# A change to a kernel

A Trainium2 kernel in raw Bass. Each change is traced through the code before it is run; then its result is given, and at the end why.

## The inputs

From the reference program:

~~~python
D_MODEL = 1024
BATCH = 1
SEQ = 256
DEPTH = 2
CHUNK = 64
Q_BLOCK = 128
MEM_LEN = 256
BRANCH_W = D_MODEL // 2
HEAD_DIM = 64
D_RNN = BRANCH_W
RNN_BLOCKS = 8
RNN_BLOCK_W = D_RNN // RNN_BLOCKS
CONV_W = 4
RG_C = 8.0
DSA_HEADS = BRANCH_W // HEAD_DIM
DSA_LATENT = 128
IDX_HEADS = 8
IDX_DIM = 64
TOPK_MAX = 256
FOX_HEADS = BRANCH_W // HEAD_DIM
MEM_HEADS = 4
MEM_HEAD_DIM = 128
NUM_BUCKETS = 32
MAX_DISTANCE = 128
D_FF = 2816
N_BRANCH = 3
EPS = 1e-6
NEG = -1e30
IN_SPLITS = (D_RNN, D_RNN,
             DSA_HEADS * HEAD_DIM, DSA_LATENT, IDX_HEADS * IDX_DIM, IDX_DIM, IDX_HEADS,
             FOX_HEADS * HEAD_DIM, FOX_HEADS * HEAD_DIM, FOX_HEADS * HEAD_DIM, FOX_HEADS,
             D_MODEL, D_MODEL, D_MODEL)
D_IN = sum(IN_SPLITS)
kernel_name = 'hybrid_chunk_causal_rglru_dsa_fox_block'
~~~

The reference program's inputs, by name, type and shape:

~~~text
x: float32 [1, 256, 1024]
mem: float32 [1, 256, 1024]
ffn1_norm: float32 [2, 1024]
ffn1_w_gu: float32 [2, 1024, 5632]
ffn1_w_down: float32 [2, 2816, 1024]
mix_norm: float32 [2, 1024]
w_in: float32 [2, 1024, 6864]
conv_w: float32 [2, 4, 512]
conv_b: float32 [2, 512]
rg_wa: float32 [2, 8, 64, 64]
rg_ba: float32 [2, 512]
rg_wx: float32 [2, 8, 64, 64]
rg_bx: float32 [2, 512]
rg_lambda: float32 [2, 512]
kv_norm: float32 [2, 128]
w_uk: float32 [2, 8, 64, 128]
w_uv: float32 [2, 8, 128, 64]
forget_bias: float32 [2, 8]
w_branch: float32 [2, 3, 512, 1024]
w_out: float32 [2, 1024, 1024]
xattn_norm: float32 [2, 1024]
mem_norm: float32 [2, 1024]
w_mq: float32 [2, 1024, 512]
w_mkv: float32 [2, 1024, 1024]
w_mo: float32 [2, 512, 1024]
ffn2_norm: float32 [2, 1024]
ffn2_w_gu: float32 [2, 1024, 5632]
ffn2_w_down: float32 [2, 2816, 1024]
t5_bias: float32 [32, 8]
final_norm: float32 [1024]
~~~

## The kernel

This version passes the check below. Parts that the changes do not touch are left out, as marked.

~~~python
from contextlib import ExitStack
import numpy as np
import concourse.bass as bass
from concourse import mybir
F32 = mybir.dt.float32
F32R = mybir.dt.float32r
ACT = mybir.ActivationFunctionType
ALU = mybir.AluOpType
AX_X = mybir.AxisListType.X
P = 128
SEQ = 256
D = 1024
KT = D // P
TT = SEQ // P
DEPTH = 2
D_FF = 2816
FT = D_FF // P
PAIRS = FT // 2
BW = 512
BT = BW // P
HD = 64
LAT = 128
HEADS = 8
CHUNK = 64
TOPK = SEQ // 4
CONV_W = 4
BUCKETS = 32
EPS = 1e-6
NEG = -1e30
TAKEN = -3e38
RG_C = 8.0
UC = 2048
HALF = UC // 2
RING = 3
# ... lines 35 to 38 left out
for _name, _w in (("xr", BW), ("gr", BW), ("qb", BW), ("ckv", LAT), ("qi", BW), ("ki", HD), ("wi", HEADS),
# ... lines 40 to 45 stand in the diff
        11: "gc2", 13: "gc3", 14: "bc1", 16: "gb0", 17: "gb1"}
# ... lines 47 to 56 left out
        self.uses = [0, 0, 0, 0]
        self.job_of = {}
        self.sum_no = {}
        self.last_sums = []
        self.turn = 0
        for st, n in (("ffn1", 0), ("ffn2", 3)):
# ... lines 63 to 82 left out
    def sum(self, name, last):
        if last:
            self.last_sums.append(name)
        else:
            self.sum_no[name] = len(self.sum_no)
# ... lines 88 to 157 left out
PLAN = Plan()
UNITS = len(PLAN.units)
ROUNDS = UNITS // RING
JOBS = len(PLAN.jobs)
# ... lines 162 to 175 left out
def block_kernel(nc, t, out):
    ctx = ExitStack()
    with ctx:
        place = {}
        floor = 16512
        def at(name, shape, dtype=F32, over=None, skip=0):
            nbytes = 4 * int(np.prod(shape[1:]))
            if over is None:
                start = at.top
                at.top += (nbytes + 31) // 32 * 32
            else:
                start = place[over] + skip
            place[name] = start
            return nc.alloc_sbuf_tensor_at(name, shape, dtype, offset=start)
        at.top = floor
        raw = at("raw", [P, RING, UC])
        w_hi = at("w_hi", [P, RING, UC], F32R)
        w_lo = at("w_lo", [P, RING, UC], F32R)
# ... lines 194 to 211 stand in the diff
        o_hi = [at(f"o_hi{i}", [P, BT, SEQ], F32R) for i in range(1)]
# ... lines 213 to 236 left out
        ql = at("ql", [P, 2, 2, P])
# ... lines 238 to 244 left out
        tab = at("tab", [HEADS, BUCKETS], over="gate", skip=2048)
        gains_in = at("gains_in", [80, P], over="lg")
        chan_in = at("chan_in", [64, P], over="lg", skip=512)
# ... lines 248 to 253 stand in the diff
        wx = at("wx", [P, BT, P])
        gains = at("gains", [P, 5, DEPTH, KT])
# ... lines 256 to 267 stand in the diff
        mx = at("mx", [P, 2, 2])
# ... lines 269 to 272 left out
        work = ctx.enter_context(nc.psum_tensor("work", [P, 4, 512], F32))
        acc = ctx.enter_context(nc.psum_tensor("acc", [P, TT, D], F32))
        brow_dram = nc.dram_tensor("brow_dram", (HEADS, P, SEQ + P), F32)
        cum_dram = nc.dram_tensor("cum_dram", (HEADS, SEQ), F32)
        def sem(name):
            return ctx.enter_context(nc.semaphore(name))
# ... lines 279 to 284 left out
        bank_free = [sem(f"bank_free{b}") for b in range(4)]
# ... lines 286 to 299 stand in the diff
        h_lo_ready = sem("h_lo_ready")
        gain_ready = sem("gain_ready")
# ... lines 302 to 308 stand in the diff
        xc_ready = sem("xc_ready")
# ... lines 310 to 328 left out
        mem_landed = sem("mem_landed")
# ... lines 330 to 340 left out
        def wait_free(eng, l, name):
            b = PLAN.bank[name]
            eng.wait_ge(bank_free[b], l * PLAN.uses[b] + PLAN.use[name] + 1)
# ... lines 344 to 346 left out
        def wait_jobs(eng, l, evacuated, free=None):
# ... lines 348 to 358 left out
        def ps2(name):
            return work[:, PLAN.bank[name], :].rearrange("p (a b) -> p a b", a=2)
# ... lines 361 to 364 left out
        def split_hi(eng, l, u, part, left, misc=False, pair=None):
            slot, turn, u0 = u
            if part == 0:
                if pair is not None:
                    eng.wait_ge(up_landed[slot], (l * (2 * PAIRS) + pair + 1) * 16)
                eng.wait_ge(landed[slot], (l * ROUNDS + turn + 1) * 16)
                if misc:
                    eng.wait_ge(misc_landed, l * 32 + 32)
                left()
            kind = "misc" if misc else None
            eng.activation(halves(w_hi, slot, kind, part), halves(raw, slot, kind, part), ACT.Copy)\
               .then_inc(hi_ready, 1)
        def split_lo(eng, l, u, part, left, misc=False, pair=None):
            slot, turn, u0 = u
            eng.wait_ge(hi_ready, l * (2 * UNITS) + u0 * 2 + part + 1)
            kind = "misc" if misc else None
            eng.tensor_tensor(halves(w_lo, slot, kind, part), halves(raw, slot, kind, part),
                              halves(w_hi, slot, kind, part).bitcast(F32), ALU.subtract).then_inc(lo_ready, 1)
        def wait_sum(eng, l, name, more=0):
# ... lines 384 to 390 stand in the diff
                wait_done(eng, l, PLAN.job_of[name])
# ... lines 392 to 397 left out
        def splits(eng, split, l, name):
            u = PLAN.units[name] + RING
            misc = u == PLAN.units["misc"]
            first = PLAN.units[("ffn2", 0, 0)]
            pair = PAIRS if u in (first, first + 1) else None
            for part in range(2):
                split(eng, l, (u % RING, u // RING, u), part, lambda: wait_left(eng, l, name), misc, pair)
        block = ctx.enter_context(nc.Block())
        @block.sync
        def _(sp):
# ... lines 408 to 436 left out
            def filler(l, name):
                which, j = name[:2], int(name[2])
                if which[0] == "b":
# ... lines 440 to 464 stand in the diff
                    for a in range(2):
                        sp.dma_start(dst_w[HD * a:HD * a + HD, :, HD * a:HD * a + HD], src[a])\
                          .then_inc(params_landed, 16)
# ... lines 468 to 486 left out
                for j in range(2):
# ... lines 488 to 494 stand in the diff
                sp.wait_ge(out_ready, tt + 1)
                sp.dma_start(out[0].rearrange("(a p) d -> p a d", p=P)[:, tt, :], final_out[:, tt, :])\
                  .then_inc(stored, 16)
# ... lines 498 to 507 stand in the diff
            g.affine_select(out=ident[:], in_=ident[:], compare_op=ALU.not_equal, fill=1.0, base=0,
                            pattern=[[-1, P]], channel_multiplier=1)
            g.affine_select(out=causal[:, P:SEQ], in_=causal[:, P:SEQ], compare_op=ALU.is_ge, fill=NEG, base=0,
                            pattern=[[-1, P]], channel_multiplier=1)
# ... lines 512 to 537 stand in the diff
                a.activation(dst[:, k, :], ps2(name)[:, k % 2, :], ACT.Copy, scale=gain[:, n, k:k + 1])\
# ... lines 539 to 546 left out
            def ffn(l, st):
# ... lines 548 to 557 left out
                def pair(i, last):
                    def nxt(c, part):
                        if not last:
                            def left():
                                if c < 2:
                                    a.wait_ge(job_done, l * JOBS + i * 2 + (PLAN.jobs[(st, 0)] + c + 1))
                                else:
# ... lines 565 to 571 stand in the diff
                    nxt(0, 0)
# ... lines 573 to 584 left out
            def filler(l, name):
                kind, j = name[:2], int(name[2])
                if kind[0] == "g" and kind != "gr":
# ... lines 588 to 592 left out
                    a.activation(gate[:, j % 2, :, :], ps2(name), ACT.Tanh, scale=0.5).then_inc(bank_of(name), 1)
                elif kind in ("qb", "qc", "kc"):
                    dst = {"qb": qb, "qc": qc, "kc": kc}[kind]
                    copy_out(l, name, dst[:, 2 * j:2 * j + 2, :])
# ... lines 597 to 622 stand in the diff
# ... lines 623 to 630 left out
                splits(a, split_hi, l, "misc")
# ... lines 632 to 644 stand in the diff
                    a.activation(lg[:, i % 2, :, 0:s_len], ps2(("dots", i))[:, :, 0:s_len], ACT.Relu)\
# ... lines 646 to 681 left out
                for s in range(STREAM + 3):
# ... lines 683 to 705 left out
                    if s < STREAM:
                        s_len = P * ((s % 8) // 4 + 1)
                        a.wait_ge(lg_ready, l * STREAM + s + 1)
                        for j in range(2):
                            e = a.activation(lg[:, s % 2, j, 0:s_len], lg[:, s % 2, j, 0:s_len], ACT.Exp,
                                             bias=nm[:, s % 2, j:j + 1], accum_out=sm[:, s % 2, j:j + 1])
                        e.then_inc(exp_ready, 1)
                    if 8 <= s + 1 < STREAM:
                        k = s + 1
# ... lines 715 to 726 stand in the diff
# ... lines 727 to 730 left out
                for j in range(4):
# ... lines 732 to 740 stand in the diff
# ... lines 741 to 744 left out
                for s in range(MEM_SLOTS + 2):
# ... lines 746 to 755 left out
                    if s < MEM_SLOTS:
                        a.wait_ge(mmax_ready, l * MEM_SLOTS + s + 1)
                        for j in range(2):
                            e = a.activation(lg[:, s % 2, j, :], ps2(("mqk", s))[:, j, :], ACT.Exp, scale=float(P) ** -0.5,
                                             bias=nm[:, s % 2, j:j + 1], accum_out=sm[:, s % 2, j:j + 1])
                        e.then_inc(bank_of(("mqk", s)), 1)
# ... lines 762 to 783 stand in the diff
                e = v.scalar_tensor_tensor(out=lo[:, k, :], in0=ps2(name)[:, k % 2, :], scalar=gain[:, n, k:k + 1],
# ... lines 785 to 787 left out
            def norm_los(l, n, order):
# ... lines 789 to 798 stand in the diff
                    v.tensor_tensor(h_f[:, c, :], h_s[:, c, :], work[:, c, SEQ:2 * SEQ], ALU.mult)\
                     .then_inc(bank_free[c], 1)
                def hidden_lo(i, c):
                    v.wait_ge(h_hi_ready, l * (2 * FT) + i * 2 + (FT * (st == "ffn2") + c + 1))
                    v.tensor_tensor(h_lo[:, c, :], h_f[:, c, :], h_hi[:, c, :].bitcast(F32), ALU.subtract)\
                     .then_inc(h_lo_ready, 1)
                def pair(i, last):
# ... lines 806 to 812 stand in the diff
# ... lines 813 to 824 left out
            def filler(l, name):
                kind, j = name[:2], int(name[2])
                if kind[0] == "b":
                    for half in range(2):
# ... lines 829 to 842 left out
                        if kind == "bb":
                            v.drain().then_inc(mrg_sum, 1)
# ... lines 845 to 896 stand in the diff
                v.memset(xr[:, :, 0:CONV_W - 1], 0.0)
                v.drain()
# ... lines 899 to 908 left out
                for i, name in enumerate(IDX_FILL):
# ... lines 910 to 913 left out
                    for j in range(2):
# ... lines 915 to 920 left out
                        v.drain()
                    if i % 4 == 3:
                        mask = chunked[:, SEQ - s_len:SEQ]
# ... lines 924 to 929 stand in the diff
                        v.tensor_scalar(f_z[:], ps("fT")[0:HEADS, 0:SEQ], fb[:, bass.ds(l, 1)], None, ALU.add)\
                         .then_inc(bank_of("fT"), 1)
                        v.drain().then_inc(fz_ready, 1)
# ... lines 933 to 967 left out
                for s in range(STREAM + 3):
# ... lines 969 to 1012 left out
                    if s < 8:
# ... lines 1014 to 1019 left out
                        if s % 4 == 3:
                            v.tensor_scalar(sc, sc, 0.5 * TAKEN, NEG, ALU.is_gt, ALU.mult)
                            v.drain()
                    if s < STREAM:
                        v.wait_ge(exp_ready, l * STREAM + s + 1)
                        v.reciprocal(ri[:, s % 2, :], sm[:, s % 2, :])
# ... lines 1026 to 1035 stand in the diff
                    if s in FILL:
# ... lines 1037 to 1039 left out
                for j in range(4):
                    v.wait_ge(mrg_hi_ready, l * 4 + j + 1)
# ... lines 1042 to 1052 stand in the diff
                for j in range(2):
                    splits(v, split_lo, l, f"mq{j}")
                for s in range(MEM_SLOTS + 2):
# ... lines 1056 to 1067 left out
                    if s < MEM_SLOTS:
                        wait_evac(v, l, ("mqk", s))
                        v.reciprocal(ri[:, s % 2, :], sm[:, s % 2, :])
                        v.drain()
                        lgs = lg[:, s % 2, :, :]
                        v.tensor_tensor(lgs, lgs, ri[:, s % 2, :].unsqueeze(2).to_broadcast([P, 2, SEQ]), ALU.mult)\
# ... lines 1074 to 1091 stand in the diff
        def _(pe):
# ... lines 1093 to 1108 stand in the diff
                    if k % (kn // 2) == 0:
# ... lines 1110 to 1139 left out
            def sum_unit(l, u, a_hi, a_lo, k0, first, last, kk_wait=None):
# ... lines 1141 to 1148 left out
                if last:
                    ready(l, u)
# ... lines 1151 to 1160 stand in the diff
                        if kk_wait:
                            kk_wait(kk)
# ... lines 1163 to 1205 left out
            for b in range(4):
# ... lines 1207 to 1222 stand in the diff
                wait_free(pe, l, "ki")
                columns(l, u, "ki", 0, P, ps("ki")[:, 0:SEQ], act_hi, act_lo, KT).then_inc(job_done, 1)
# ... lines 1225 to 1229 left out
                for i, name in enumerate(IDX_FILL):
# ... lines 1231 to 1237 left out
                    if i == 3:
# ... lines 1239 to 1242 left out
                        mm.then_inc(job_done, 1)
                        wait_free(pe, l, "fT")
                        for tt in range(TT):
                            mm = pe.transpose(ps("fT")[0:HEADS, tt * P:tt * P + P], nat[:, tt, NAT - HEADS:NAT], ident[:])
# ... lines 1247 to 1253 stand in the diff
                                mm = pe.matmul(ps2(("rg", m))[:, n, :], w[:, m, :], xc[:, m, :], start=True, stop=True)
                            mm.then_inc(job_done, 1)
# ... lines 1256 to 1263 left out
                for s in range(STREAM + 3):
# ... lines 1265 to 1308 left out
                    if 8 <= s + 1 < STREAM:
                        k = s + 1
                        blk, h, base, m = slot_of(k)
                        wait_jobs(pe, l, ["qb0", "qb1"], ("ql", k))
                        for j in range(2):
                            mm = pe.matmul(ps(("ql", k))[:, j * P:j * P + P], w_uk[base:base + HD, m + j, :],
# ... lines 1315 to 1322 stand in the diff
                    filler(l, name)
                for j in range(4):
                    sum_unit(l, unit(f"out{j}"), mrg_hi, mrg_lo, 2 * j, j == 0, j == 3,
# ... lines 1326 to 1333 stand in the diff
                    if 0 <= s - 1 < MEM_SLOTS:
# ... lines 1335 to 1351 left out
                    if s < MEM_SLOTS:
# ... lines 1353 to 1357 left out
                        mm.then_inc(job_done, 1)
                    if s < 2:
                        v_unit(l, f"mv{s}", mem_hi, mem_lo)
# ... lines 1361 to 1368 stand in the diff
        "rg_wx", "rg_bx", "rg_lambda", "kv_norm", "w_uk", "w_uv", "forget_bias", "w_branch", "w_out", "xattn_norm",
# ... lines 1370 to 1383 left out
~~~

## The check

Each version is built for the chip and then run in the instruction-level simulator with its race detector on. The run must end, and the outputs must be finite and agree with the reference within bounds. A version can fail by a data race, a semaphore race, a deadlock, NaN or inf, wrong values, a read of memory that it has not written, or a refusal by the build. The simulator fills memory that was never written with NaN and refuses most reads of bytes that still belong to an earlier tile.

## Change 1, to the kernel above

~~~diff
--- before.py
+++ after.py
@@ -40,6 +40,8 @@
                   ("qc", BW), ("kc", BW), ("vc", BW), ("f", HEADS), ("ga", D), ("gb", D), ("gc", D)):
     COL[_name] = _at
     _at += _w
+SUMS_OF = (4, 4, 2, 4, 4, 4)
+SSQ = sum(SUMS_OF)
 HEAD_PAIRS = ((0, 2), (1, 3), (4, 6), (5, 7))
 STREAM = 16
 FILL = {0: "ga0", 1: "ga1", 2: "ba0", 3: "ga2", 4: "ga3", 5: "ba1", 7: "gc0", 9: "gc1", 10: "bc0",
@@ -194,18 +196,19 @@
         x = at("x", [P, TT, D])
         act_hi = at("act_hi", [P, KT, SEQ], F32R)
         act_lo = at("act_lo", [P, KT, SEQ], F32R)
-        xn = at("xn", [P, TT, D])
-        rg_i = at("rg_i", [P, BT, SEQ], over="xn")
-        rg_a = at("rg_a", [P, BT, SEQ], over="xn", skip=4096)
-        fox_bias = at("fox_bias", [P, HEADS, SEQ], over="xn")
-        mrg_lo = at("mrg_lo", [P, KT, SEQ], F32R, over="xn")
+        junk = at("junk", [P, 2 * TT, 512], over="act_hi")
+        mem_x = at("mem_x", [P, TT, D])
+        rg_i = at("rg_i", [P, BT, SEQ], over="mem_x")
+        rg_a = at("rg_a", [P, BT, SEQ], over="mem_x", skip=4096)
+        fox_bias = at("fox_bias", [P, HEADS, SEQ], over="mem_x")
+        mrg_lo = at("mrg_lo", [P, KT, SEQ], F32R, over="mem_x")
         xr = at("xr", [P, BT, SEQ + CONV_W])
         gr = at("gr", [P, BT, SEQ])
         xc = at("xc", [P, BT, SEQ])
         rg_r = at("rg_r", [P, BT, SEQ])
         mem_hi = at("mem_hi", [P, KT, SEQ], F32R, over="xr")
         mem_lo = at("mem_lo", [P, KT, SEQ], F32R, over="xr", skip=8192)
-        mem_junk = at("mem_junk", [P, TT, D], over="xr")
+        mem_junk = at("mem_junk", [P, 2 * TT, 512], over="xr")
         merged = at("merged", [P, KT, SEQ])
         final_gain = at("final_gain", [P, D], over="merged")
         final_out = at("final_out", [P, TT, D], over="xr")
@@ -248,6 +251,7 @@
         causal = at("causal", [P, SEQ])
         chunked = at("chunked", [P, SEQ])
         ident = at("ident", [P, P])
+        diag = at("diag", [P, TT, P])
         w_uk = at("w_uk", [P, BT, LAT])
         w_uv = at("w_uv", [P, HEADS, HD])
         wa = at("wa", [P, BT, P])
@@ -256,12 +260,14 @@
         chan = at("chan", [P, 8, DEPTH, BT])
         gain = at("gain", [P, 5, KT])
         ch = at("ch", [P, 8, BT])
-        kvg = at("kvg", [P, DEPTH, LAT])
+        kvg = at("kvg", [P, LAT])
         fb = at("fb", [HEADS, DEPTH])
-        ssq = at("ssq", [P, TT])
+        ssq = at("ssq", [P, TT, 2])
         ms = at("ms", [P, TT])
         rstd = at("rstd", [P, TT])
-        minus_half = at("minus_half", [P, TT])
+        minus_half = at("minus_half", [P, 1])
+        one_lat = at("one_lat", [P, 1])
+        soft = at("soft", [P, BT])
         wi = at("wi", [P, TT, HEADS])
         cum = at("cum", [P, TT, HEADS])
         top8 = at("top8", [P, 8])
@@ -286,14 +292,12 @@
         job_done = sem("job_done")
         acc_done = sem("acc_done")
         x_ready = sem("x_ready")
-        x_in = sem("x_in")
+        x_in = [sem(f"x_in{tt}") for tt in range(TT)]
         gains_landed = sem("gains_landed")
         consts_landed = sem("consts_landed")
         params_landed = sem("params_landed")
         ssq_ready = sem("ssq_ready")
-        ms_ready = sem("ms_ready")
         rstd_ready = sem("rstd_ready")
-        xn_ready = sem("xn_ready")
         act_hi_ready = sem("act_hi_ready")
         silu_ready = sem("silu_ready")
         h_hi_ready = sem("h_hi_ready")
@@ -302,7 +306,7 @@
         consts_ready = sem("consts_ready")
         vec_ready = sem("vec_ready")
         setup_pe = sem("setup_pe")
-        setup_act = sem("setup_act")
+        soft_ready = sem("soft_ready")
         brow_ready = sem("brow_ready")
         brow_stored = sem("brow_stored")
         t5_landed = sem("t5_landed")
@@ -384,7 +388,7 @@
             eng.wait_ge(sum_used, l * PLAN.sums + more + PLAN.sum_no[name])
         def wait_left(eng, l, name):
             if name in PLAN.last_sums:
-                eng.wait_ge(acc_done, l * 8 + 2 * (PLAN.last_sums.index(name) + 1))
+                eng.wait_ge(acc_done, l * 16 + 4 * (PLAN.last_sums.index(name) + 1))
             elif name in PLAN.sum_no:
                 wait_sum(eng, l, name, 1)
             else:
@@ -440,25 +444,15 @@
                     branch(l, name, "abc".index(which[1]), j)
                 else:
                     w_in(l, name, COL[which] + 256 * j)
-            sp.dma_start(x[:], t["x"][0].rearrange("(a p) d -> p a d", p=P)).then_inc(x_in, 16)
-            for n, name in enumerate(("ffn1_norm", "mix_norm", "xattn_norm", "ffn2_norm", "mem_norm")):
-                sp.dma_start(gains_in[16 * n:16 * n + 16, :], t[name].rearrange("l (k p) -> (l k) p", p=P))\
-                  .then_inc(gains_landed, 16)
-            for n in range(CONV_W):
-                sp.dma_start(chan_in[8 * n:8 * n + 8, :], t["conv_w"][:, n, :].rearrange("l (k p) -> l k p", p=P))\
-                  .then_inc(gains_landed, 16)
-            for n, name in enumerate(("conv_b", "rg_ba", "rg_bx", "rg_lambda")):
-                sp.dma_start(chan_in[32 + 8 * n:40 + 8 * n, :], t[name].rearrange("l (k p) -> (l k) p", p=P))\
-                  .then_inc(gains_landed, 16)
-            for l in range(DEPTH):
-                sp.dma_start(kvg[:, l, :], t["kv_norm"][l:l + 1, :].partition_broadcast(P)).then_inc(consts_landed, 16)
-            sp.dma_start(fb[:], t["forget_bias"].rearrange("l h -> h l"), allow_slow_non_contiguous=True).then_inc(consts_landed, 16)
-            sp.dma_start(tab[:], t["t5_bias"].rearrange("b h -> h b"), allow_slow_non_contiguous=True).then_inc(consts_landed, 16)
+            for tt in range(TT):
+                sp.dma_start(x[:, tt, :], t["x"][0].rearrange("(a p) d -> p a d", p=P)[:, tt, :]).then_inc(x_in[tt], 16)
             with sp.Fori(0, DEPTH) as l:
                 ffn(l, "ffn1", t["ffn1_w_gu"], t["ffn1_w_down"])
                 sp.dma_start(w_uk[:], t["w_uk"][bass.ds(l, 1)].rearrange("o (m a) d c -> (a d) (o m) c", a=2))\
                   .then_inc(params_landed, 16)
                 sp.dma_start(w_uv[:], t["w_uv"][bass.ds(l, 1)].rearrange("o h c d -> c (o h) d"))\
+                  .then_inc(params_landed, 16)
+                sp.dma_start(kvg[:], t["kv_norm"][bass.ds(l, 1)].rearrange("o c -> (o c)").partition_broadcast(P))\
                   .then_inc(params_landed, 16)
                 for w, dst_w in ((t["rg_wa"], wa), (t["rg_wx"], wx)):
                     src = w[bass.ds(l, 1)].rearrange("o (m a) c d -> a c (o m) d", a=2)
@@ -488,7 +482,7 @@
                     u = unit(f"mo{j}")
                     load(l, u, cols(l, t["w_mo"], 0, D, 2 * j, 2), dst(u, 2))
                 ffn(l, "ffn2", t["ffn2_w_gu"], t["ffn2_w_down"])
-            sp.wait_ge(x_ready, 2 + 8 * (DEPTH - 1) + 6)
+            sp.wait_ge(x_ready, 4 + 16 * (DEPTH - 1) + 12)
             sp.dma_start(final_gain[:], t["final_norm"].rearrange("(o d) -> o d", o=1).partition_broadcast(P))\
               .then_inc(final_gain_landed, 16)
             for tt in range(TT):
@@ -498,10 +492,13 @@
             sp.wait_ge(stored, 16 * TT)
         @block.gpsimd
         def _(g):
+            g.dma_start(fb[:], t["forget_bias"].rearrange("l h -> h l"), allow_slow_non_contiguous=True).then_inc(consts_landed, 16)
+            g.dma_start(tab[:], t["t5_bias"].rearrange("b h -> h b"), allow_slow_non_contiguous=True).then_inc(consts_landed, 16)
             g.memset(ident[:], 0.0)
             g.memset(causal[:], 0.0)
             g.memset(chunked[:], 0.0)
             g.memset(minus_half[:], -0.5)
+            g.memset(one_lat[:], 1.0 / LAT)
             g.memset(wa[:], 0.0)
             g.memset(wx[:], 0.0)
             g.drain()
@@ -512,26 +509,43 @@
             g.affine_select(out=chunked[:, P + CHUNK:SEQ], in_=chunked[:, P + CHUNK:SEQ], compare_op=ALU.is_ge,
                             fill=NEG, base=-CHUNK, pattern=[[0, CHUNK]], channel_multiplier=1)
             g.drain().then_inc(consts_ready, 1)
+            for tt in range(TT):
+                g.wait_ge(x_in[tt], 16)
+                g.sem_inc(x_ready, 2)
             g.wait_ge(brow_ready, 1)
             g.dma_start(brow_dram[:, :, :], brow[:].unsqueeze(1).to_broadcast([HEADS, P, SEQ + P])).then_inc(brow_stored, 16)
             g.wait_ge(brow_stored, 16)
             g.dma_start(t5[:], bass.AP(tensor=brow_dram, offset=SEQ - 1 - P,
                                        ap=[[SEQ + P - 1, P], [P * (SEQ + P), HEADS], [1, SEQ]]))\
              .then_inc(t5_landed, 16)
-            def power(l, n):
-                g.wait_ge(ms_ready, l * 6 + (n + 1))
-                g.tensor_tensor(rstd[:], ms[:], minus_half[:], ALU.pow).then_inc(rstd_ready, 1)
+            def power(l, n, tt, diagonal=True):
+                step = SUMS_OF[n] // TT
+                g.wait_ge(ssq_ready, l * SSQ + (sum(SUMS_OF[:n]) + step * (tt + 1)))
+                if step == 2:
+                    g.tensor_tensor(ms[:, tt:tt + 1], ssq[:, tt, 0:1], ssq[:, tt, 1:2], ALU.add)
+                else:
+                    g.tensor_tensor(ms[:, tt:tt + 1], ssq[:, tt, 0:1], one_lat[:], ALU.mult)
+                g.drain()
+                g.tensor_scalar(ms[:, tt:tt + 1], ms[:, tt:tt + 1], EPS, None, ALU.add)
+                g.drain()
+                e = g.tensor_tensor(rstd[:, tt:tt + 1], ms[:, tt:tt + 1], minus_half[:], ALU.pow)
+                if diagonal:
+                    g.drain()
+                    e = g.tensor_scalar(diag[:, tt, :], ident[:], rstd[:, tt:tt + 1], None, ALU.mult)
+                e.then_inc(rstd_ready, 1)
             with g.Fori(0, DEPTH) as l:
-                for n in range(6):
-                    power(l, n)
-            power(DEPTH, 0)
+                for n in range(len(SUMS_OF)):
+                    for tt in range(TT):
+                        power(l, n, tt, SUMS_OF[n] > TT)
+            for tt in range(TT):
+                power(DEPTH, 0, tt, False)
         @block.scalar
         def _(a):
-            def squares(l, n, st):
-                for tt in range(TT):
-                    a.wait_ge(x_ready, l * 8 + (2 * st + tt + 1))
-                    a.activation(xn[:, tt, :], x[:, tt, :], ACT.Square, accum_out=ssq[:, tt:tt + 1])\
-                     .then_inc(ssq_ready, 1)
+            def squares(l, st):
+                for b in range(2 * TT):
+                    a.wait_ge(x_ready, l * 16 + (4 * st + b + 1))
+                    a.activation(junk[:, b, :], x[:, b // 2, (b % 2) * 512:(b % 2) * 512 + 512], ACT.Square,
+                                 scale=D ** -0.5, accum_out=ssq[:, b // 2, b % 2:b % 2 + 1]).then_inc(ssq_ready, 1)
             def norm_hi(l, n, k, dst, name, order):
                 if k % 2 == 0:
                     wait_done(a, l, name)
@@ -565,7 +579,7 @@
                                     wait_sum(a, l, (st, 0, 2), i + 1)
                             split_hi(a, l, ffn_unit(st, i + 1, c), part, left,
                                      pair=i + (1 + PAIRS * (st == "ffn2")) if c < 2 else None)
-                        elif st == "ffn1":
+                        elif st == "ffn1" and c < 2:
                             split_hi(a, l, (c, PLAN.units["xr0"] // RING, PLAN.units["xr0"] + c), part,
                                      lambda: wait_left(a, l, (st, i, c)))
                     hidden(i, 0)
@@ -597,26 +611,32 @@
                 elif kind == "vc":
                     copy_out(l, name, vc[:, :, 256 * j:256 * j + 256])
                 splits(a, split_hi, l, name)
-            a.wait_ge(vec_ready, 1)
-            a.activation(ql[:, 0, 0, 0:8], chan[:, 7, :, :].rearrange("p l m -> p (l m)"), ACT.Abs)
-            a.drain()
-            a.activation(ql[:, 0, 0, 8:16], ql[:, 0, 0, 0:8], ACT.Exp, scale=-1.0)
-            a.drain()
-            a.activation(ql[:, 0, 0, 16:24], ql[:, 0, 0, 8:16], ACT.Ln, bias=1.0).then_inc(setup_act, 1)
+            def first_split(l, c, parts=(0, 1)):
+                def left():
+                    if c < 2:
+                        a.wait_ge(bank_free[c], l * PLAN.uses[c] + 1)
+                    else:
+                        a.wait_ge(x_ready, l * 16 + 4)
+                for part in parts:
+                    split_hi(a, l, (c, 0, c), part, left, pair=0 if c < 2 else None)
+            for n, name in enumerate(("ffn1_norm", "mix_norm", "xattn_norm", "ffn2_norm", "mem_norm")):
+                a.dma_start(gains_in[16 * n:16 * n + 16, :], t[name].rearrange("l (k p) -> (l k) p", p=P))\
+                 .then_inc(gains_landed, 16)
+            a.dma_start(chan_in[0:32, :], t["conv_w"].rearrange("l n (k p) -> (l n k) p", p=P)).then_inc(gains_landed, 16)
+            for n, name in enumerate(("conv_b", "rg_ba", "rg_bx", "rg_lambda")):
+                a.dma_start(chan_in[32 + 8 * n:40 + 8 * n, :], t[name].rearrange("l (k p) -> (l k) p", p=P))\
+                 .then_inc(gains_landed, 16)
             with a.Fori(0, DEPTH) as l:
-                squares(l, 0, 0)
-                for c in range(RING):
-                    def left():
-                        if c < 2:
-                            a.wait_ge(job_done, l * JOBS)
-                        else:
-                            a.wait_ge(acc_done, l * 8)
-                    for part in range(2):
-                        split_hi(a, l, (c, 0, c), part, left, pair=0 if c < 2 else None)
+                first_split(l, 0)
+                squares(l, 0)
+                first_split(l, 1, (0,))
                 norm_his(l, 0)
+                first_split(l, 1, (1,))
+                first_split(l, 2)
                 ffn(l, "ffn1")
-                squares(l, 1, 1)
+                squares(l, 1)
                 norm_his(l, 1)
+                splits(a, split_hi, l, ("ffn1", PAIRS - 1, 2))
                 for j in range(2):
                     copy_out(l, f"xr{j}", xr[:, 2 * j:2 * j + 2, CONV_W - 1:CONV_W - 1 + SEQ])
                     splits(a, split_hi, l, f"xr{j}")
@@ -632,13 +652,19 @@
                 wait_evac(a, l, "nat")
                 for tt in range(TT):
                     a.activation(c_nat[:, tt, :], nat[:, tt, HEADS:HEADS + LAT], ACT.Square,
-                                 accum_out=ssq[:, tt:tt + 1]).then_inc(ssq_ready, 1)
+                                 accum_out=ssq[:, tt, 0:1]).then_inc(ssq_ready, 1)
                 for j in range(2):
                     copy_out(l, f"qi{j}", qi[:, 2 * j:2 * j + 2, :])
                     splits(a, split_hi, l, f"qi{j}")
                 for i, name in enumerate(IDX_FILL):
                     blk, h, base, m = slot_of(i)
                     s_len = P * (blk + 1)
+                    if i == 0:
+                        a.activation(soft[:], ch[:, 7, :], ACT.Abs)
+                        a.drain()
+                        a.activation(soft[:], soft[:], ACT.Exp, scale=-1.0)
+                        a.drain()
+                        a.activation(soft[:], soft[:], ACT.Ln, bias=1.0).then_inc(soft_ready, 1)
                     wait_done(a, l, ("dots", i))
                     if i >= 2:
                         a.wait_ge(score_step, l * 8 + (i - 1))
@@ -715,12 +741,12 @@
                         copy_out(l, ("ql", k), ql[:, k % 2, :, :],
                                  ps(("ql", k))[:, 0:2 * P].rearrange("p (h t) -> p h t", h=2))
                     if s == 8:
-                        a.dma_start(xn[:], t["mem"][0].rearrange("(a p) d -> p a d", p=P)).then_inc(mem_landed, 16)
+                        a.dma_start(mem_x[:], t["mem"][0].rearrange("(a p) d -> p a d", p=P)).then_inc(mem_landed, 16)
                     if s == 10:
                         a.wait_ge(mem_landed, l * 16 + 16)
-                        for tt in range(TT):
-                            a.activation(mem_junk[:, tt, :], xn[:, tt, :], ACT.Square, accum_out=ssq[:, tt:tt + 1])\
-                             .then_inc(ssq_ready, 1)
+                        for b in range(2 * TT):
+                            a.activation(mem_junk[:, b, :], mem_x[:, b // 2, (b % 2) * 512:(b % 2) * 512 + 512], ACT.Square,
+                                         scale=D ** -0.5, accum_out=ssq[:, b // 2, b % 2:b % 2 + 1]).then_inc(ssq_ready, 1)
                     if 13 <= s < 17:
                         for k in (2 * (s - 13), 2 * (s - 13) + 1):
                             norm_hi(l, 4, k, mem_hi, ("mt", k // 2), 2)
@@ -732,9 +758,10 @@
                     a.wait_ge(mrg_sum, l * 4 + j + 1)
                     a.activation(mrg_hi[:, 2 * j:2 * j + 2, :], merged[:, 2 * j:2 * j + 2, :], ACT.Copy, scale=0.5)\
                      .then_inc(mrg_hi_ready, 1)
-                for j in range(4):
+                for j in range(3):
                     splits(a, split_hi, l, f"out{j}")
-                squares(l, 4, 2)
+                squares(l, 2)
+                splits(a, split_hi, l, "out3")
                 for j in range(2):
                     copy_out(l, f"mk{j}", mem_k[:, 2 * j:2 * j + 2, :])
                     splits(a, split_hi, l, f"mk{j}")
@@ -762,22 +789,14 @@
                     if s < 2:
                         copy_out(l, f"mv{s}", mem_v[:, :, 256 * s:256 * s + 256])
                         splits(a, split_hi, l, f"mv{s}")
-                for j in range(2):
-                    splits(a, split_hi, l, f"mo{j}")
-                squares(l, 5, 3)
+                splits(a, split_hi, l, "mo0")
+                squares(l, 3)
                 norm_his(l, 3)
+                splits(a, split_hi, l, "mo1")
                 ffn(l, "ffn2")
-            squares(DEPTH, 0, 0)
+            squares(DEPTH, 0)
         @block.vector
         def _(v):
-            def mean_squares(l, n, width):
-                v.wait_ge(ssq_ready, l * 12 + (2 * n + 2))
-                v.tensor_scalar(ms[:], ssq[:], 1.0 / width, EPS, ALU.mult, ALU.add).then_inc(ms_ready, 1)
-            def norm_rows(l, n, src):
-                v.wait_ge(rstd_ready, l * 6 + (n + 1))
-                for tt in range(TT):
-                    v.tensor_scalar(xn[:, tt, :], src[:, tt, :], rstd[:, tt:tt + 1], None, ALU.mult)\
-                     .then_inc(xn_ready, 1)
             def norm_lo(l, n, k, hi, lo, name, order):
                 if k % 2 == 0:
                     v.wait_ge(act_hi_ready, l * 40 + (order * 8 + k + 2))
@@ -789,10 +808,11 @@
                 for k in range(KT):
                     norm_lo(l, n, k, act_hi, act_lo, ("nt", n, k // 2), order)
             def residual(l, st, scale):
-                for tt in range(TT):
-                    v.wait_ge(acc_done, l * 8 + (2 * st + tt + 1))
-                    v.scalar_tensor_tensor(out=x[:, tt, :], in0=acc[:, tt, :], scalar=scale, in1=x[:, tt, :],
-                                           op0=ALU.mult, op1=ALU.add).then_inc(x_ready, 1)
+                for b in range(2 * TT):
+                    cols = slice((b % 2) * 512, (b % 2) * 512 + 512)
+                    v.wait_ge(acc_done, l * 16 + (4 * st + b + 1))
+                    v.scalar_tensor_tensor(out=x[:, b // 2, cols], in0=acc[:, b // 2, cols], scalar=scale,
+                                           in1=x[:, b // 2, cols], op0=ALU.mult, op1=ALU.add).then_inc(x_ready, 1)
             def ffn(l, st):
                 def hidden(i, c):
                     v.wait_ge(silu_ready, l * (2 * FT) + i * 2 + (FT * (st == "ffn2") + c + 1))
@@ -806,7 +826,7 @@
                     def nxt(c, part):
                         if not last:
                             split_lo(v, l, ffn_unit(st, i + 1, c), part, None)
-                        elif st == "ffn1":
+                        elif st == "ffn1" and c < 2:
                             split_lo(v, l, (c, PLAN.units["xr0"] // RING, PLAN.units["xr0"] + c), part, None)
                     hidden(i, 0)
                     nxt(0, 0)
@@ -845,52 +865,44 @@
                 splits(v, split_lo, l, name)
             v.wait_ge(setup_pe, 2)
             v.tensor_copy(gains[:].rearrange("p n l k -> p (n l k)"), work[:, 0, 0:80])
-            v.tensor_copy(chan[:].rearrange("p n l m -> p (n l m)"), work[:, 1, 0:64])
+            v.tensor_copy(chan[:, 0:CONV_W, :, :].rearrange("p n l m -> p l n m"),
+                          work[:, 1, 0:32].rearrange("p (l n m) -> p l n m", l=DEPTH, m=BT))
+            v.tensor_copy(chan[:, 4, :, :], work[:, 1, 32:40].rearrange("p (l m) -> p l m", l=DEPTH))
+            v.tensor_scalar(chan[:, 5:7, :, :].rearrange("p n l m -> p (n l m)"), work[:, 1, 40:56], 0.5, None, ALU.mult)
+            v.tensor_copy(chan[:, 7, :, :], work[:, 1, 56:64].rearrange("p (l m) -> p l m", l=DEPTH))
             v.drain().then_inc(vec_ready, 1)
-            v.tensor_scalar(chan[:, 5:7, :, :], chan[:, 5:7, :, :], 0.5, None, ALU.mult)
-            v.wait_ge(setup_act, 1)
-            v.tensor_scalar(ql[:, 0, 0, 0:8], chan[:, 7, :, :].rearrange("p l m -> p (l m)"), -1.0, 0.0, ALU.mult, ALU.max)
-            v.drain()
-            v.tensor_tensor(ql[:, 0, 0, 0:8], ql[:, 0, 0, 0:8], ql[:, 0, 0, 16:24], ALU.add)
-            v.drain()
-            v.tensor_scalar(chan[:, 7, :, :].rearrange("p l m -> p (l m)"), ql[:, 0, 0, 0:8], -RG_C / 2, None, ALU.mult)
-            v.wait_ge(consts_landed, 64)
+            v.wait_ge(consts_landed, 32)
             for first, n, b in bucket_runs():
                 v.tensor_copy(brow[:, first:first + n], tab[:, b:b + 1].to_broadcast([HEADS, n]))
             v.memset(brow[:, SEQ - 1 + P:SEQ + P], 0.0)
             v.drain().then_inc(brow_ready, 1)
-            v.wait_ge(x_in, 16)
-            v.sem_inc(x_ready, 2)
             with v.Fori(0, DEPTH) as l:
                 v.tensor_copy(gain[:], gains[:, :, bass.ds(l, 1), :].rearrange("p n o k -> p n (o k)"))
                 v.tensor_copy(ch[:], chan[:, :, bass.ds(l, 1), :].rearrange("p n o k -> p n (o k)"))
                 v.drain().then_inc(gain_ready, 1)
-                mean_squares(l, 0, D)
-                norm_rows(l, 0, x)
-                for c in range(RING - 1):
-                    split_lo(v, l, (c, 0, c), 0, None)
-                    split_lo(v, l, (c, 0, c), 1, None)
+                for part in range(2):
+                    split_lo(v, l, (0, 0, 0), part, None)
+                split_lo(v, l, (1, 0, 1), 0, None)
                 norm_los(l, 0, 0)
-                split_lo(v, l, (2, 0, 2), 0, None)
-                split_lo(v, l, (2, 0, 2), 1, None)
+                split_lo(v, l, (1, 0, 1), 1, None)
+                for part in range(2):
+                    split_lo(v, l, (2, 0, 2), part, None)
                 ffn(l, "ffn1")
                 residual(l, 0, 0.5)
-                mean_squares(l, 1, D)
-                norm_rows(l, 1, x)
                 norm_los(l, 1, 1)
+                splits(v, split_lo, l, ("ffn1", PAIRS - 1, 2))
                 for name in ("xr0", "xr1", "gr0", "gr1"):
                     splits(v, split_lo, l, name)
                 wait_done(v, l, "nat")
                 v.tensor_copy(nat[:], ps("nat")[:, 0:TT * NAT].rearrange("p (a n) -> p a n", a=TT))\
                  .then_inc(bank_of("nat"), 1)
-                mean_squares(l, 2, LAT)
                 splits(v, split_lo, l, "misc")
                 v.tensor_scalar(wi[:], nat[:, :, 0:HEADS], HEADS ** -0.5, HD ** -0.5, ALU.mult, ALU.mult)
-                v.wait_ge(rstd_ready, l * 6 + 3)
-                v.wait_ge(consts_landed, 64)
+                v.wait_ge(rstd_ready, l * 12 + 6)
+                v.wait_ge(params_landed, l * 112 + 112)
                 for tt in range(TT):
                     v.scalar_tensor_tensor(out=c_nat[:, tt, :], in0=nat[:, tt, HEADS:HEADS + LAT], scalar=rstd[:, tt:tt + 1],
-                                           in1=kvg[:, bass.ds(l, 1), :].rearrange("p o c -> p (o c)"), op0=ALU.mult,
+                                           in1=kvg[:], op0=ALU.mult,
                                            op1=ALU.mult).then_inc(c_ready, 1)
                 wait_evac(v, l, "xr0")
                 wait_evac(v, l, "xr1")
@@ -924,6 +936,13 @@
                         v.tensor_tensor(sc, sc, mask, ALU.add)
                         v.drain()
                     v.drain().then_inc(score_step, 1)
+                    if i == 1:
+                        v.wait_ge(soft_ready, l + 1)
+                        v.tensor_scalar(ch[:, 7, :], ch[:, 7, :], -1.0, 0.0, ALU.mult, ALU.max)
+                        v.drain()
+                        v.tensor_tensor(ch[:, 7, :], ch[:, 7, :], soft[:], ALU.add)
+                        v.drain()
+                        v.tensor_scalar(ch[:, 7, :], ch[:, 7, :], -RG_C / 2, None, ALU.mult)
                     if i == 3:
                         v.wait_ge(t5_landed, 16)
                         wait_done(v, l, "fT")
@@ -1026,10 +1045,6 @@
                         v.drain()
                         v.tensor_tensor(lgs, lgs, ri[:, s % 2, :].unsqueeze(2).to_broadcast([P, 2, s_len]), ALU.mult)\
                          .then_inc(p_ready, 1)
-                    if s == 11:
-                        mean_squares(l, 3, D)
-                    if s == 12:
-                        norm_rows(l, 3, xn)
                     if 13 <= s < 17:
                         for k in (2 * (s - 13), 2 * (s - 13) + 1):
                             norm_lo(l, 4, k, mem_hi, mem_lo, ("mt", k // 2), 2)
@@ -1042,11 +1057,10 @@
                     v.scalar_tensor_tensor(out=mrg_lo[:, 2 * j:2 * j + 2, :], in0=merged[:, 2 * j:2 * j + 2, :], scalar=0.5,
                                            in1=mrg_hi[:, 2 * j:2 * j + 2, :].bitcast(F32), op0=ALU.mult,
                                            op1=ALU.subtract).then_inc(mrg_ready, 1)
-                for j in range(4):
+                for j in range(3):
                     splits(v, split_lo, l, f"out{j}")
                 residual(l, 1, 1.0)
-                mean_squares(l, 4, D)
-                norm_rows(l, 4, x)
+                splits(v, split_lo, l, "out3")
                 for j in range(2):
                     splits(v, split_lo, l, f"mk{j}")
                 norm_los(l, 2, 3)
@@ -1074,18 +1088,15 @@
                          .then_inc(mp_ready, 1)
                     if s < 2:
                         splits(v, split_lo, l, f"mv{s}")
-                for j in range(2):
-                    splits(v, split_lo, l, f"mo{j}")
+                splits(v, split_lo, l, "mo0")
                 residual(l, 2, 1.0)
-                mean_squares(l, 5, D)
-                norm_rows(l, 5, x)
                 norm_los(l, 3, 4)
+                splits(v, split_lo, l, "mo1")
                 ffn(l, "ffn2")
                 residual(l, 3, 0.5)
-            mean_squares(DEPTH, 0, D)
             v.wait_ge(final_gain_landed, 16)
-            v.wait_ge(rstd_ready, DEPTH * 6 + 1)
             for tt in range(TT):
+                v.wait_ge(rstd_ready, DEPTH * 12 + tt + 1)
                 v.scalar_tensor_tensor(out=final_out[:, tt, :], in0=x[:, tt, :], scalar=rstd[:, tt:tt + 1],
                                        in1=final_gain[:], op0=ALU.mult, op1=ALU.mult).then_inc(out_ready, 1)
         @block.tensor
@@ -1093,16 +1104,19 @@
             def ready(l, u, part=1):
                 slot, turn, u0 = u
                 pe.wait_ge(lo_ready, l * (2 * UNITS) + u0 * 2 + (part + 1 + 2 * RING))
-            def transposes(l, n, src, tag):
+            def rows_over_rms(l, name, k, tt, src):
+                return pe.matmul(ps2(name)[:, k % 2, tt * P:tt * P + P], src[:, tt, k * P:(k + 1) * P], diag[:, tt, :],
+                                 start=True, stop=True)
+            def transposes(l, n):
+                place = (0, 1, 4, 5)[n]
                 for j in range(4):
-                    transpose_job(l, (tag, n, j) if tag == "nt" else (tag, j), j, src)
-            def transpose_job(l, name, j, src):
-                wait_free(pe, l, name)
-                for kk in range(2):
-                    for tt in range(TT):
-                        mm = pe.transpose(ps2(name)[:, kk, tt * P:tt * P + P],
-                                          src[:, tt, (2 * j + kk) * P:(2 * j + kk + 1) * P], ident[:])
-                mm.then_inc(job_done, 1)
+                    wait_free(pe, l, ("nt", n, j))
+                for tt in range(TT):
+                    pe.wait_ge(rstd_ready, l * 12 + (2 * place + tt + 1))
+                    for k in range(KT):
+                        mm = rows_over_rms(l, ("nt", n, k // 2), k, tt, x)
+                        if tt == TT - 1 and k % 2:
+                            mm.then_inc(job_done, 1)
             def columns(l, u, name, col, width, out_ps, x_hi, x_lo, kn, wait_k=None, last=True):
                 slot = u[0]
                 for k in range(kn):
@@ -1151,10 +1165,10 @@
                     if kk_wait:
                         kk_wait(1)
                     for tt in range(TT):
-                        for kk in range(2):
-                            for nh in range(2):
+                        for nh in range(2):
+                            for kk in range(2):
                                 mm = group(kk, tt, nh)
-                        mm.then_inc(acc_done, 1)
+                            mm.then_inc(acc_done, 1)
                 else:
                     for kk in range(2):
                         ready(l, u, kk)
@@ -1207,16 +1221,14 @@
                 pe.sem_inc(bank_free[b], 1)
             pe.sem_inc(lo_ready, 2 * RING)
             pe.wait_ge(consts_ready, 1)
-            pe.wait_ge(gains_landed, 13 * 16)
+            pe.wait_ge(gains_landed, 10 * 16)
             pe.transpose(work[:, 0, 0:80], gains_in[:], ident[0:80, 0:80]).then_inc(setup_pe, 1)
             pe.transpose(work[:, 1, 0:64], chan_in[:], ident[0:64, 0:64]).then_inc(setup_pe, 1)
             pe.wait_ge(vec_ready, 1)
             with pe.Fori(0, DEPTH) as l:
-                pe.wait_ge(xn_ready, l * 10 + 2)
-                transposes(l, 0, xn, "nt")
+                transposes(l, 0)
                 ffn(l, "ffn1", 0)
-                pe.wait_ge(xn_ready, l * 10 + 4)
-                transposes(l, 1, xn, "nt")
+                transposes(l, 1)
                 for n, name in enumerate(("xr0", "xr1", "gr0", "gr1")):
                     two_tiles(l, name, wait_k=("nt", 1) if n == 0 else None)
                 u = unit("misc")
@@ -1247,7 +1259,7 @@
                         mm.then_inc(job_done, 1)
                     if i == 4:
                         pe.wait_ge(xc_ready, l + 1)
-                        pe.wait_ge(params_landed, l * 96 + 96)
+                        pe.wait_ge(params_landed, l * 112 + 112)
                         for m in range(BT):
                             wait_free(pe, l, ("rg", m))
                             for n, w in enumerate((wa, wx)):
@@ -1315,8 +1327,12 @@
                                            qb[base:base + HD, m + j, blk * P:blk * P + P], start=True, stop=True)
                         mm.then_inc(job_done, 1)
                     if 13 <= s < 17:
-                        pe.wait_ge(xn_ready, l * 10 + 6)
-                        transpose_job(l, ("mt", s - 13), s - 13, xn)
+                        pe.wait_ge(rstd_ready, l * 12 + 8)
+                        wait_free(pe, l, ("mt", s - 13))
+                        for k in (2 * (s - 13), 2 * (s - 13) + 1):
+                            for tt in range(TT):
+                                mm = rows_over_rms(l, ("mt", s - 13), k, tt, mem_x)
+                        mm.then_inc(job_done, 1)
                     if s in FILL:
                         filler(l, FILL[s])
                 for name in AFTER:
@@ -1326,8 +1342,7 @@
                              lambda kk, j=j: pe.wait_ge(mrg_ready, l * 4 + j + 1))
                 two_tiles(l, "mk0", x_hi=mem_hi, x_lo=mem_lo, needs=[("mt", j) for j in range(4)])
                 two_tiles(l, "mk1", x_hi=mem_hi, x_lo=mem_lo)
-                pe.wait_ge(xn_ready, l * 10 + 8)
-                transposes(l, 2, xn, "nt")
+                transposes(l, 2)
                 two_tiles(l, "mq0", wait_k=("nt", 2))
                 two_tiles(l, "mq1")
                 for s in range(MEM_SLOTS + 2):
@@ -1361,8 +1376,7 @@
                 wait_jobs(pe, l, [("mpv", k) for k in range(MEM_SLOTS)])
                 for j in range(2):
                     sum_unit(l, unit(f"mo{j}"), o_hi[0], o_lo[0], 2 * j, j == 0, j == 1)
-                pe.wait_ge(xn_ready, l * 10 + 10)
-                transposes(l, 3, xn, "nt")
+                transposes(l, 3)
                 ffn(l, "ffn2", 3)
 _SHAPE_OUT = (1, SEQ, D)
 _INS = ("x", "mem", "ffn1_norm", "ffn1_w_gu", "ffn1_w_down", "mix_norm", "w_in", "conv_w", "conv_b", "rg_wa", "rg_ba",
~~~

### Trace

1. Hunks in order.
 - `SUMS_OF`, `SSQ`: new counts 4,4,2,4,4,4 = 22.
 - SBUF: `xn` becomes `mem_x`; `junk` lies over `act_hi`; `diag`, `one_lat`, `soft` are new; `kvg` holds one layer; `ssq` is [P,TT,2]; `minus_half` is [P,1].
 - Semaphores: `x_in` is a list; `ms_ready`, `xn_ready`, `setup_act` go; `soft_ready` comes.
 - SP: x in two DMAs, `kvg` per layer, setup loads moved to ACT and GpSimd.
 - GpSimd: first `x_ready` increments and the whole rstd and `diag` work.
 - ACT: squares in four blocks, reordered splits, softplus per layer.
 - VectorE: row scaling removed, residual in four blocks, setup rewritten.
 - TensorE: transposes become matmuls with `diag`; `acc_done` four per last sum.

2. Space. `mem_x` equals `xn` in size, and `junk` is 4*512*4 = 8192 bytes, exactly `act_hi` (8*256*4). Growth is `diag` 1024, less 512 for `kvg`, plus two 32-byte slots. The total cannot be formed; growth is about 0.6 KiB.

3. Setup counts. `gains_landed`: 5 norms + 1 conv + 4 = 10, and TensorE waits `10 * 16`. `consts_landed`: fb and tab, 32. `conv_w` rows go (l n k), 2*4*4 = 32, and the copy reads `"p (l n m) -> p l n m"` into `chan[:, 0:CONV_W]` permuted the same way. Columns 40:56 hold rg_ba and rg_bx in (n l m) order, halved once. No wrong index here.

4. Can startup deadlock? GpSimd drains to `consts_ready`, TensorE transposes, VectorE copies and gives `vec_ready`, then `brow_ready`. GpSimd waits x_in and then `brow_ready`; VectorE needs no GpSimd power before that. The chain has no cycle.

5. `x_ready`. GpSimd adds 2 after each half, so 4 stand before layer 0. Block b=0 waits 1, b=2 waits 3, which only the second half can give. Each layer adds 4 residuals of 4 = 16. Layer 1 st 0 b 3 waits 16+4 = 20 = 4+16. SP's final wait is 4+16+12 = 32, after the mo residual of layer 1. Final squares wait up to 36, the full total.

6. `acc_done`. Loop order tt, nh, kk with `mm.then_inc(acc_done, 1)` per (tt, nh) gives 4 per last sum, 16 per layer; `residual` waits `l*16 + 4*st+b+1` and reads bank b of `acc`. TensorE then writes other banks, so there is no bank conflict. The kk loop is innermost, so the increment follows both contributions. `wait_left` uses 4*(index+1). Agreement throughout.

7. `ssq_ready` and `rstd_ready`. Prefix sums are 0,4,8,10,14,18. For kv, step 1: waits 8+1, 8+2, matching two Squares. Others step 2: tt 0 waits two blocks. `rstd_ready` rises 2 per norm, 12 per layer: kv waits 6, mem 8, `place` 4 gives 9 and 10, final 25 and 26. All match. D**-0.5 inside Square gives x²/D; kv is multiplied by 1/LAT. EPS is added once.

8. GpSimd hazards. Each dependent op is separated by `g.drain()`, operands are SBUF, and `ident` and the constants are drained before. Is `diag` overwritten while TensorE reads it? A new write for norm n+1 waits `ssq_ready`, which needs ACT past `norm_his` (TensorE's job done) or past x_ready after acc_done. Ordered. For mem, the earlier mix jobs were waited by ACT long before. `ssq` rewriting is ordered by the same loop; after kv, VectorE's `c_ready` leads on to TensorE and the later streams.

9. The matmul: lhsT = `src[:, tt, k*P:...]`, rhs = `diag[:, tt, :]`; the output is x[tok, col]*rstd[tok] transposed, fp32 with K=128. Each is a complete group with `start=True, stop=True`; the Trainium skill's PSUM page says the first flag clears bits and not data, so the bank's other three blocks stay.

10. `transposes` waits free for all four jobs before any is written. Would two j on one bank deadlock? The bank assignment is in the omitted Plan lines. There are four work banks and a `turn` counter; nothing printed shows a repeat. This remains an unverified place. The job increments still come in order j=0..3 at tt=1, odd k.

11. `junk` over `act_hi`. squares(l,1) writes after x_ready 5, thus after the first last-sum block; the Trainium skill's TensorE page says matmuls complete in program order, so every up-projection read is over. VectorE's `norm_lo` reads precede its residual. `norm_hi` then rewrites `act_hi` only after a TensorE job that waited both rstd values, which waited all four squares. For st 2 the fillers, and for st 3 the mq units, precede the sums likewise. No race.

12. Split order must follow unit numbers. ACT does 0, 1a, norm, 1b, 2; VectorE does the same. The old slot reuse wait is `bank_free[c] >= l*uses[c]+1`: layer 0 gets TensorE's initial 1; layer 1 needs all evacuations of bank c, including `then_inc(bank_free[c], 1)` on the last hidden product, so weights in slots 0 and 1 are consumed. Slot 2 waits `x_ready` l*16+4, after acc_done.

13. Moved splits. `("ffn1", PAIRS - 1, 2)` + 3 is xr0+2 = gr0, slot 2, on both engines after the norm; TensorE needs only xr0 and xr1 earlier. out3's split gives a unit past mk0 and mk1, so those can run while squares waits. mo1's split is ffn2's third unit, not needed by the transposes. VectorE's residual waits only TensorE. No cycle found.

14. The removed `xn_ready` path formerly put VectorE's `gain` copy before TensorE and ACT. What now orders ACT's read of `gain`? `v.drain().then_inc(gain_ready, 1)` is kept in the unchanged part; its waiter is in omitted lines (539 to 546 hold the norm code of ACT). It cannot be quoted. ACT is the other reader of `gain`.

15. Softplus. ACT reads `ch[:, 7, :]`, drains between the steps, and gives `soft_ready`; VectorE waits l+1 at i==1, then writes `ch` with drains. The last write has no drain, but round i=2 drains before its `score_step`, and ACT from i=4 waits three of those; the rg jobs come at i=4. `v.wait_ge(soft_ready, l + 1)` closes the order against ACT's reads.

16. `params_landed`: w_uk, w_uv, kvg and four halves = 7*16 = 112; both waits changed. The next layer's `kvg` load comes behind ffn1 loads that need VectorE's later splits, so the old read is past. The 1-D `partition_broadcast` yields P by LAT.

17. mem: DMA into `mem_x`, squares, then TensorE reads it at s 13..16 after rstd 8. `mrg_lo` over it is written after `norm_lo` waited those jobs.

18. Forecast: a pass. The riskiest new access is `junk` over `act_hi`, closed by `a.wait_ge(x_ready, l * 16 + (4 * st + b + 1))`. What remains is the unseen bank map of the four nt jobs (a deadlock if shared) and the unseen `gain_ready` wait (a race if absent).

Verdict before the run: it passes the check (chance of passing: 80 in 100).

### Result

The version failed with a data race.

~~~text
RaceCondition: Single-core race (core 0)
READ(nat_86) without proper synchronization with prior op WRITE(nat_86) which is DVE instruction #184, but this READ is only synchronized with DVE instructions through #179.
Prior Instruction I-2545 : DVE TensorCopy wait:S[job_done]>=R[DVE_tmp_2542] out=[dt.float32@nat_86_set:[[288, 128], [1, 288]]] in=[dt.float32@work_set+1024:[[2048, 128], [1, 288]]]  update:S[bank_free2]++1
Current Instruction I-2554 : DVE TensorScalarPtr out=[dt.float32@wi_127_set:[[16, 128], [1, 16]]] in=[dt.float32@nat_86_set:[[288, 128], [144, 2], [1, 8]], 0.3535533905932738, 0.125] op0=AluOpType.mult reverse0=False op1=AluOpType.mult reverse1=False apply_transpose=False is_tensor_scalar_addr=False is_scalar_tensor_tensor=False is_tensor_tensor_scan=False negate_second_output=False 
~~~

## Trying a fix

The message names two VectorE instructions. The prior write, DVE #184, is `v.tensor_copy(nat[:], ...)`; the current read, printed as I-2554, is the `v.tensor_scalar(wi[:], nat[:, :, 0:HEADS], ...)` after it, synchronized only through DVE #179. Program order on VectorE does not make that read safe. Before the change, `mean_squares(l, 2, LAT)` stood between them: its `ssq_ready` wait needed the squares that ACT issues after `wait_evac(a, l, "nat")`, hence after the copy. The change removed that call. `splits(v, split_lo, l, "misc")` waits only for splits that ACT issues before that evacuation wait, and the `rstd_ready` wait comes after the `wi` read. A repair has to complete the `nat` copy before `wi` reads it; a `v.drain()` directly before that read does so without a new count. The `c_nat` reads are covered by `rstd_ready`. The other removed `mean_squares` calls leave no such pair printed.

~~~diff
--- before.py
+++ after.py
@@ -898,4 +898,5 @@
                  .then_inc(bank_of("nat"), 1)
                 splits(v, split_lo, l, "misc")
+                v.drain()
                 v.tensor_scalar(wi[:], nat[:, :, 0:HEADS], HEADS ** -0.5, HD ** -0.5, ALU.mult, ALU.mult)
                 v.wait_ge(rstd_ready, l * 12 + 6)
~~~

The drain completes the `nat` copy before `wi` is computed, as other drains in this kernel do for dependent VectorE steps. It touches no semaphore count and no space, and waits on no other engine, so it adds no cycle. The remaining risk is a second fault that this race hid: the last `ch` write of the softplus, the left-out `gain_ready` wait, or a later read in the stream. The printed order covers the softplus write, so a pass is likely. Chance of passing: 77 in 100.

The patched version passed the check.

The passing run confirms that the unordered `nat` read was the only fault that the check reports; the patched version was not run on a chip. The drain cures it: the copy is complete before `wi` is computed. It also waits for the two misc `split_lo` instructions, on which `wi` does not depend. A `wait_evac(v, l, "nat")` at the same place, the form ACT uses, would wait for the copy's own increment. The body of `wait_evac` is among the left-out lines; that it waits for this count is read from its name and from the copy's `then_inc(bank_of("nat"), 1)`. No part of the change is undone.

## Why change 1 failed

The rule comes from the message and the Trainium skill's page on VectorE: program order on one engine does not make a read after a write safe. Before the change the `ssq_ready` wait inside `mean_squares(l, 2, LAT)` protected the `wi` read, although it was written for `ssq`: the count it asked for could only come after the copy's own increment.

On a chip harm looks unlikely: two `split_lo` instructions lie between, and that page measured one intervening DVE op as removing the stale read. That is a measurement, not a guarantee; this kernel's case is not run on a chip.

The trace in hindsight. No step visited the removal of `mean_squares(l, 2, LAT)`. Step 1 records only "VectorE: row scaling removed" for that engine's norms, and step 7 counts `rstd_ready` ("kv waits 6") without asking which line stands before that wait. It was assumed that a wait whose value is right also stands early enough, and that the deleted `ssq_ready` wait guarded only `ssq`.

The printed VectorE hunk and the order of ACT's misc split and `wait_evac(a, l, "nat")` together suffice to find the fault.

Step 8 checked drains between dependent GpSimd operations, but no step asked the same of VectorE's `nat`. Step 18's forecast of a pass was false. It ranked `junk` and two unseen places as the main risks; the failing run reports none of them, and the patched version passes with all three as they were.

To carry over. When a change deletes a helper that contains a semaphore wait, list every later access on that engine that the wait also ordered after earlier work, the engine's own earlier writes included. Check that a remaining wait or drain which implies completion of that work stands before the first such access.
